# A change to a kernel

A Trainium2 kernel in raw Bass. Each change is traced through the code before it is run; then its result is given, and at the end why.

## The inputs

From the reference program:

~~~python
D_MODEL = 1024
BATCH = 1
SEQ = 256
DEPTH = 2
DEC_BATCH = 8
DEC_SEQ = 16
PAST_LEN = 128
CHUNK = 64
H_A = 4
DH_A = 64
H_B = 4
DK_B = 64
DV_B = 128
GATE_RANK = 16
GATE_TAU = 16.0
GLA_BLOCK = 64
H_C = 4
DH_C = 64
H_IDX = 4
D_IDX = 64
TOPK_MAX = 256
D_FF = 2816
SB_BLOCK = 128
DSA_BLOCK = 64
MACARON_W = 0.5
EPS = 1e-6
MIX_WIDTH = H_A * DH_A + H_B * DV_B + H_C * DH_C
IN_COLS = (H_A * DH_A, H_A * DH_A, H_A * DH_A,
           H_B * DK_B, H_B * DK_B, H_B * DV_B, H_B * DV_B, GATE_RANK,
           H_C * DH_C, DH_C, DH_C, H_IDX * D_IDX, D_IDX, H_IDX)
D_IN = sum(IN_COLS)
SPLIT_POINTS = tuple(int(v) for v in np.cumsum(IN_COLS)[:-1])
kernel_name = 'hybrid_stream_encoder_step'
_drawn_inputs = setup_inputs
def setup_inputs(seed: int = 0) -> dict:
    key = jax.random.key(seed)
    ks = jax.random.split(key, 24)
    nrm = lambda k, shape, s: jax.random.normal(k, shape, jnp.float32) * s
    return {
        'x_prompt': nrm(ks[0], (BATCH, SEQ, D_MODEL), 1.0),
        'x_sample': nrm(ks[1], (DEC_BATCH, DEC_SEQ, D_MODEL), 1.0),
        'cache_k_sb': nrm(ks[2], (DEPTH, DEC_BATCH, PAST_LEN, H_A, DH_A), 1.0),
        'cache_v_sb': nrm(ks[3], (DEPTH, DEC_BATCH, PAST_LEN, H_A, DH_A), 1.0),
        'cache_k_dsa': nrm(ks[4], (DEPTH, DEC_BATCH, PAST_LEN, DH_C), 1.0),
        'cache_v_dsa': nrm(ks[5], (DEPTH, DEC_BATCH, PAST_LEN, DH_C), 1.0),
        'cache_k_idx': nrm(ks[6], (DEPTH, DEC_BATCH, PAST_LEN, D_IDX), 1.0),
        'state_gla': nrm(ks[7], (DEPTH, DEC_BATCH, H_B, DK_B, DV_B), 0.5),
        'c_prompt': nrm(ks[8], (BATCH, D_MODEL), 1.0),
        'c_sample': nrm(ks[9], (DEC_BATCH, D_MODEL), 1.0),
        'w_ada': nrm(ks[10], (DEPTH, D_MODEL, 9 * D_MODEL), 0.5 * D_MODEL ** -0.5),
        'b_ada': nrm(ks[11], (DEPTH, 9 * D_MODEL), 0.01),
        'norm_gains': 1.0 + nrm(ks[12], (DEPTH, 6, D_MODEL), 0.05),
        'w_ffn1_in': nrm(ks[13], (DEPTH, D_MODEL, 2 * D_FF), D_MODEL ** -0.5),
        'w_ffn1_out': nrm(ks[14], (DEPTH, D_FF, D_MODEL), D_FF ** -0.5),
        'w_ffn2_in': nrm(ks[15], (DEPTH, D_MODEL, 2 * D_FF), D_MODEL ** -0.5),
        'w_ffn2_out': nrm(ks[16], (DEPTH, D_FF, D_MODEL), D_FF ** -0.5),
        'w_in': nrm(ks[17], (DEPTH, D_MODEL, D_IN), D_MODEL ** -0.5),
        'w_gla_gate': nrm(ks[18], (DEPTH, GATE_RANK, H_B * DK_B), GATE_RANK ** -0.5),
        'b_gla_gate': nrm(ks[19], (DEPTH, H_B * DK_B), 0.1),
        'gla_norm': 1.0 + nrm(ks[20], (DEPTH, H_B * DV_B), 0.05),
        'w_out': nrm(ks[21], (DEPTH, MIX_WIDTH, D_MODEL), MIX_WIDTH ** -0.5),
    }
def setup_inputs(seed=0):
    import zlib
    import numpy as np
    out = dict(_drawn_inputs(seed))
    spreads = {}
    factors = {}
    for name, (base, spread) in spreads.items():
        noise = np.random.default_rng([zlib.crc32(name.encode()), seed]).standard_normal(out[name].shape)
        drawn = base * np.exp(spread * noise) if base else spread * noise
        out[name] = __import__('jax').numpy.asarray(drawn.astype(out[name].dtype))
    for name, factor in factors.items():
        out[name] = (out[name] * factor).astype(out[name].dtype)
    return out
~~~

## The kernel

This version passes the check below. Parts that the changes do not touch are left out, as marked.

~~~python
from contextlib import ExitStack
import concourse.bass as bass
from concourse import mybir
ALU = mybir.AluOpType
ACT = mybir.ActivationFunctionType
F32 = mybir.dt.float32
F32R = mybir.dt.float32r
AX = mybir.AxisListType.X
P = 128
EPS = 1e-6
MACARON_W = 0.5
GATE_TAU = 16.0
# ... lines 13 to 18 left out
        self.sem = ctx.enter_context(nc.semaphore(name))
        self.per_layer, self.step, self.start, self.before = per_layer, step, start, before
    def credit(self, engine):
        engine.sem_inc(self.sem, self.start)
    def at(self, layer, n):
        return layer * (self.per_layer * self.step) + (n * self.step + (self.start + self.before * self.step))
def encoder_program(nc, T):
    x_prompt, x_sample = T["x_prompt"], T["x_sample"]
    _, SEQ, D = x_prompt.shape
    B, S, _ = x_sample.shape
    DEPTH, _, PAST, HA, DH = T["cache_k_sb"].shape
    HB, DK, DV = T["state_gla"].shape[2:]
    FF = T["w_ffn1_out"].shape[1]
    RANK = T["w_gla_gate"].shape[1]
    NSEQ = 1 + B
    DIN = T["w_in"].shape[2]
# ... lines 35 to 39 left out
    TT = N // P
    KD = D // P
    KF = FF // P
# ... lines 43 to 59 left out
    U_F1IN, U_F1OUT = 0, KF
    U_WIN = U_F1OUT + KF // 2
    U_WOUT = U_WIN + NU // 2
    U_F2IN = U_WOUT + KD // 2
    U_F2OUT = U_F2IN + KF
    UNITS = U_F2OUT + KF // 2
    assert UNITS % 2 == 0
    WOUT_CHUNKS = (0, 6, 2, 4)
    TILES = (2, 0, 1)
    Y_BANK = (2, 0, 4)
    PT_BANK = (6, 7, 2, 3)
# ... lines 71 to 77 stand in the diff
        def place(name, shape, dt=F32, at=None):
            size = 4
            for n in shape[1:]:
                size *= n
            size = (size + 31) // 32 * 32
            if at is None:
# ... lines 84 to 86 left out
        x = place("x", [P, TT, D])
# ... lines 88 to 99 left out
        head = w_gate_sb[0:24, 0:P]
        params_t = place("params_t", [P, P + 24])
        ident = place("ident", [P, P])
        stat = place("stat", [P, 8 * TT])
# ... lines 104 to 138 left out
        hid_hi = put("hid_hi", [P, KF, N], F32R)
        hid_lo = put("hid_lo", [P, KF, N], F32R)
# ... lines 141 to 144 left out
        put = overlay(KF * N * 4 * 2 + 3 * D * 4)
        square_out = put("square_out", [P, D])
        put = overlay(KF * N * 4)
# ... lines 148 to 153 left out
        TM = put("TM", [P, TT, TM_W])
        kc_dup = put("kc_dup", [P, N])
        ki_dup = put("ki_dup", [P, N])
        phase = NU * N * 4 + TT * TM_W * 4 + 2 * N * 4
# ... lines 158 to 206 left out
        att = put("att", [P, TT, HB * P])
# ... lines 208 to 215 left out
        ps = ctx.enter_context(nc.psum_tensor("ps", [P, 8, 512], F32))
        def sig(name, per_layer, step=1, start=0, before=0):
            return Signal(ctx, nc, name, per_layer, step, start, before)
        sem = lambda name: ctx.enter_context(nc.semaphore(name))
# ... lines 220 to 230 left out
        raw_landed = [sig(f"raw_landed{i}", UNITS // 2, 32) for i in range(2)]
        gate_cols_landed = sig("gate_cols_landed", 1, 16)
        params_landed = sig("params_landed", 1, 5 * 16)
        hi_ready = sig("hi_ready", UNITS)
        lo_ready = sig("lo_ready", UNITS, start=2)
        unit_used = sig("unit_used", UNITS, start=2)
# ... lines 237 to 239 left out
        head_landed = sig("head_landed", 1, 32, before=1)
        head_tr = sig("head_tr", 1, before=1)
# ... lines 242 to 246 left out
        silu_ready = sig("silu_ready", 2 * KF)
        hidden_ready = sig("hidden_ready", 2 * KF, start=2)
        y_done = sig("y_done", 3 * (TT - 1))
        y_left_squared = sig("y_left_squared", 3 * TT)
        y_right_gated = sig("y_right_gated", 3 * TT)
        y_left_mean = sig("y_left_mean", 3 * TT)
        y_std = sig("y_std", 3 * TT)
        x_ready = sig("x_ready", 3 * TT)
        x_std = sig("x_std", 3 * TT, before=TT)
        x_normed = sig("x_normed", 3 * TT, before=TT)
# ... lines 257 to 260 left out
        gain_folded = sig("gain_folded", 4, before=1)
# ... lines 262 to 265 left out
        head_copied = sig("head_copied", 1)
# ... lines 267 to 339 left out
        def wait_y(engine, l, nth, k):
            if k < TT - 1:
                engine.wait_ge(y_done.sem, y_done.at(l, nth * (TT - 1) + k + 1))
            else:
                engine.wait_ge(unit_used.sem, unit_used.at(l, (U_WIN, U_F2IN, UNITS)[nth]))
# ... lines 345 to 353 left out
        def _(sp):
            sp.dma_start(x[:, 2, :], x_sample.rearrange("b s d -> (b s) d")).then_inc(x_landed, 16)
            sp.dma_start(x[:, 0:2, :], x_prompt[0].rearrange("(t p) d -> p t d", p=P)).then_inc(x_landed, 16)
            def hidden_columns(w, layer, slot, i, s):
                for half in range(2):
                    src = w[layer, :, bass.ds(i * 256 + (half * FF + s * P), P)]
                    sp.dma_start(w_raw[slot][:, half * 1024:(half + 1) * 1024]
                                 .rearrange("p (k n) -> p k n", n=P),
                                 src.rearrange("(k p) n -> p k n", p=P)
                                 ).then_inc(raw_landed[slot].sem, 16)
            for nth in (-2, -1):
                for q in range(4):
                    sp.wait_ge(ada_used.sem, ada_used.at(0, 4 * nth + q - 1))
                    sp.dma_start(w_ada_sb[q % 2][:],
                                 T["w_ada"][0, q * 256:(q + 1) * 256, (nth + 2) * 1024:(nth + 3) * 1024]
# ... lines 369 to 375 stand in the diff
                    with sp.Fori(first, KF // 2) as i:
                        for s in range(2):
                            slot_free(i * 2 + (u0 + s))
                            hidden_columns(w, l, (u0 + s) % 2, i, s)
                def proj_out(w, u0, chunks):
                    def pair(i, s):
                        slot = (u0 + s) % 2
                        slot_free(i * 2 + (u0 + s))
                        for half in range(2):
                            sp.dma_start(w_raw[slot][:, half * 1024:(half + 1) * 1024],
                                         w[l, bass.ds(i * 512 + (s * 256 + half * P), P), :]
                                         ).then_inc(raw_landed[slot].sem, 16)
                    with sp.Fori(0, chunks // 4) as i:
# ... lines 389 to 392 left out
                def w_in_regular(u, s, col):
                    slot = (U_WIN + s) % 2
                    slot_free(u)
                    for half in range(2):
                        src = T["w_in"][l, half * 512:(half + 1) * 512, bass.ds(col, 256)]
                        sp.dma_start(w_raw[slot][:, half * 1024:(half + 1) * 1024]
                                     .rearrange("p (k n) -> p k n", n=256),
                                     src.rearrange("(k p) n -> p k n", p=P)).then_inc(raw_landed[slot].sem, 16)
                slot_free(1)
                hidden_columns(T["w_ffn1_in"], l, 1, 0, 1)
                ffn_in(T["w_ffn1_in"], U_F1IN, 1)
                proj_out(T["w_ffn1_out"], U_F1OUT, KF)
                slot = U_WIN % 2
                slot_free(U_WIN)
                first = w_raw[slot][:].rearrange("p (k n) -> p k n", n=256)
                rows = lambda a, b: T["w_in"][l, :, a:b].rearrange("(k p) n -> p k n", p=P)
                sp.dma_start(first[:, :, 0:128], rows(C_KV, C_KV + 128)).then_inc(raw_landed[slot].sem, 16)
                sp.dma_start(first[:, :, 128:196], rows(C_KI, C_KI + 68)).then_inc(raw_landed[slot].sem, 16)
                sp.dma_start(first[:, :, 196:256], rows(C_GB - 28, C_GB + 32)).then_inc(gate_cols_landed.sem, 16)
                w_in_regular(U_WIN + 1, 1, C_QI)
                w_in_regular(U_WIN + 2, 2, C_QC)
                with sp.Fori(0, 4) as i:
# ... lines 415 to 417 left out
                for u, chunk in enumerate(WOUT_CHUNKS):
                    slot = (U_WOUT + u) % 2
                    slot_free(U_WOUT + u)
                    for half in range(2):
                        row = (chunk + half) * P
                        sp.dma_start(w_raw[slot][:, half * 1024:(half + 1) * 1024],
# ... lines 424 to 433 stand in the diff
        @block.gpsimd
        def _(pool):
            def keep_where(t, pattern, base, channel, compare, fill):
                pool.affine_select(out=t, in_=t, compare_op=compare, fill=fill, base=base,
                                   pattern=pattern, channel_multiplier=channel)
                pool.drain()
            def load_head(layer):
                pool.dma_start(head[0:16, :], T["b_ada"][layer, 0:2 * D].rearrange("(r p) -> r p", p=P)).then_inc(head_landed.sem, 16)
                pool.dma_start(head[16:24, :], T["norm_gains"][layer, 0].rearrange("(r p) -> r p", p=P)).then_inc(head_landed.sem, 16)
            load_head(0)
            pool.memset(ident[:], 0.0)
            pool.drain()
            keep_where(ident[:], [[-1, P]], 0, 1, ALU.not_equal, 1.0)
# ... lines 447 to 476 left out
            pool.affine_select(out=sb_mask_c[:, 0:16], in_=sb_mask_c[:, 0:16], compare_op=ALU.is_ge, fill=1.0,
                               base=15, pattern=[[0, 16]], channel_multiplier=-1)
            pool.drain()
            pool.sem_inc(consts_ready, 1)
            def first_split(layer, u):
# ... lines 482 to 488 stand in the diff
                pool.wait_ge(gate_mm.sem, gate_mm.at(l, 0))
                pass_gate()
                for dst, src in (
                    (params[0:72, :], T["b_ada"][l].rearrange("(r p) -> r p", p=P)),
                    (params[72:120, :], T["norm_gains"][l].rearrange("g (r p) -> (g r) p", p=P)),
                    (params[120:124, :], T["gla_norm"][l].rearrange("(r p) -> r p", p=P)),
                    (params[124:126, :], T["b_gla_gate"][l].rearrange("(r p) -> r p", p=P)),
# ... lines 496 to 504 stand in the diff
                        pass_gate()
                        pool.dma_start(w_ada_sb[q % 2][:],
                                       T["w_ada"][layer, q * 256:(q + 1) * 256, bass.ds(component * 1024, 1024)]
                                       .rearrange("(k p) n -> p k n", p=P)).then_inc(ada_landed[q % 2].sem, 16)
                ada_component(0, l, 2)
                with pool.Fori(1, ADA_LAST1 + 1) as i:
                    ada_component(i, l, i + 2)
                pool.wait_ge(ada_used.sem, ada_used.at(l, 4 * ADA_F2))
                pass_gate()
                pool.dma_start(k_sb_raw[:],
                               T["cache_k_sb"][l].rearrange("b p h d -> p b (h d)")).then_inc(k_cache_landed.sem, 16)
                for half in range(2):
                    pool.dma_start(kc_raw[:, :, half, :],
                                   T["cache_k_dsa"][l].rearrange("b p d -> p b d")).then_inc(k_cache_landed.sem, 16)
                    pool.dma_start(ki_raw[:, :, half, :],
                                   T["cache_k_idx"][l].rearrange("b p d -> p b d")).then_inc(k_cache_landed.sem, 16)
                first_split(l, U_WIN)
                pool.wait_ge(act_ready.sem, act_ready.at(l, 2 * KD))
                pass_gate()
                for half in range(2):
                    pool.dma_start(vc_past[:, :, half, :],
                                   T["cache_v_dsa"][l].rearrange("b p d -> p b d")).then_inc(v_cache_landed[0].sem, 16)
# ... lines 527 to 543 left out
                pass_gate()
                pool.dma_start(va_past[:], T["cache_v_sb"][l].rearrange("b p h d -> p b (h d)")).then_inc(v_cache_landed[1].sem, 16)
# ... lines 546 to 559 left out
                pass_gate()
                for c in range(2):
                    pool.dma_start(gstate[:, :, c, :],
                                   T["state_gla"][l, :, 2 * c:2 * c + 2].rearrange("b h k v -> (h k) b v")
                                   ).then_inc(gstate_landed.sem, 16)
                for name, col, width in (("k_sb", TM_KA, 256), ("v_sb", TM_VA, 256), ("k_dsa", TM_KV, 64),
                                         ("v_dsa", TM_KV + 64, 64), ("k_idx", TM_KI, 64)):
                    dst = T[f"new_{name}_p"][l, 0]
                    dst = dst.rearrange("(t p) h d -> p t (h d)", p=P) if width == 256 else dst.rearrange("(t p) d -> p t d", p=P)
                    pool.dma_start(dst, TM[:, 0:2, col:col + width]).then_inc(rows_stored.sem, 16)
                    dst = T[f"new_{name}_s"][l]
# ... lines 571 to 573 left out
                pass_gate()
                for c in range(2):
                    pool.dma_start(T["new_gla_p"][l, 0, 2 * c:2 * c + 2].rearrange("h k v -> (h k) v"),
                                   states[:, NBP - 1, c, :]).then_inc(states_stored.sem, 16)
                    pool.dma_start(T["new_gla_s"][l, :, 2 * c:2 * c + 2].rearrange("b h k v -> (h k) b v"),
                                   gstate_new[:, :, c, :]).then_inc(states_stored.sem, 16)
                for h in range(HB):
                    if h == 0:
                        pool.wait_ge(silu_r_ready.sem, silu_r_ready.at(l, 1))
                    pool.wait_ge(gla_copied.sem, gla_copied.at(l, h + 1))
                    pool.tensor_tensor(gla_out[:, h, :], gla_out[:, h, :], U[:, RB + h, :], ALU.mult).then_inc(gla_gated.sem, 1)
                pool.wait_ge(kt_tr.sem, kt_tr.at(l, 8))
# ... lines 586 to 594 stand in the diff
        def _(act):
            u_even.credit(act)
            ada_rows_ready.credit(act)
            act.wait_ge(c_zeroed, 1)
            act.dma_start(c_rows[0:1, :], T["c_prompt"]).then_inc(c_landed, 16)
            act.dma_start(c_rows[1:NSEQ, :], T["c_sample"]).then_inc(c_landed, 16)
# ... lines 601 to 609 left out
                act.wait_ge(ada_tr.sem, ada_tr.at(l, nth))
                act.activation(ada_rows[:], ps[:, bank, 0:256], ACT.Copy).then_inc(ada_rows_ready.sem, 1)
            act.wait_ge(x_landed, 32)
            for k in range(TT):
                sum_x(k)
            ada(0, -2, 0)
# ... lines 616 to 622 stand in the diff
                    act.activation(w_hi[slot][:], w_raw[slot][:], ACT.Copy).then_inc(hi_ready.sem, 1)
                def split_hi_in_loop(j, u):
                    slot = u % 2
                    act.wait_ge(raw_landed[slot].sem, raw_landed[slot].at(l, 0) + (j * 16 + (u // 2 + 1) * 32))
                    act.wait_ge(unit_used.sem, unit_used.at(l, 0) + (j + (u - 1)))
                    act.activation(w_hi[slot][:], w_raw[slot][:], ACT.Copy).then_inc(hi_ready.sem, 1)
                def modulate(nth):
                    act.wait_ge(gain_folded.sem, gain_folded.at(l, nth))
# ... lines 631 to 635 left out
                def sum_y(nth, k):
                    wait_y(act, l, nth, k)
                    act.activation(square_out[:, 0:512], y_half(TILES[k], 0), ACT.Square, scale=float(D) ** -0.5,
                                   accum_out=st(k, LEFT_SUM)).then_inc(y_left_squared.sem, 1)
                    act.wait_ge(y_right_gated.sem, y_right_gated.at(l, TT * nth + k + 1))
                    act.activation(square_out[:, 512:1024], y_half(TILES[k], 1), ACT.Square, scale=float(D) ** -0.5,
                                   accum_out=st(k, RIGHT_SUM))
                    act.drain()
                    act.wait_ge(y_left_mean.sem, y_left_mean.at(l, TT * nth + k + 1))
                    act.activation(st(k, Y_STD), st(k, RIGHT_SUM), ACT.Sqrt, bias=st(k, LEFT_MEAN)).then_inc(y_std.sem, 1)
                def sum_new_x(nth, k):
# ... lines 647 to 652 stand in the diff
                        act.wait_ge(gate_cols_landed.sem, gate_cols_landed.at(l, 1))
                    split_hi(u, u % 2)
                    sum_y(nth, 1)
                    sum_y(nth, 2)
                    sum_new_x(nth, 1)
                    sum_new_x(nth, 2)
                def hidden(u0, h0, j, s):
                    split_hi_in_loop(j, u0 + s + 1)
                    if s == 3:
                        return
                    finish(u0, h0, j, s)
                def finish(u0, h0, j, s):
                    act.wait_ge(unit_used.sem, unit_used.at(l, u0 + s + 1) + j)
                    act.wait_ge(hidden_ready.sem, hidden_ready.at(l, h0 + s - 1) + j)
                    act.activation(silu_g[:, s % 2, :], ps[:, 2 * (s % 2), 0:N], ACT.Silu).then_inc(silu_ready.sem, 1)
                def four_hidden(u0, h0, j, nth):
                    for s in range(4):
                        hidden(u0, h0, j, s)
                    ada(l, nth)
                    finish(u0, h0, j, 3)
                def proj_out(u0, units, ahead=True):
                    with act.Fori(0, (units - 1) // 2) as i:
# ... lines 675 to 680 left out
                with act.Fori(0, ADA_LAST1) as i:
                    four_hidden(U_F1IN, 0, i * 4, i)
                hidden(U_F1IN, 0, KF - 2, 0)
                split_hi(U_F1OUT, U_F1OUT % 2)
                ada(l, ADA_LAST1)
                finish(U_F1IN, 0, KF - 2, 1)
                proj_out(U_F1OUT, KF // 2, ahead=False)
                renorm(0, U_WIN)
                modulate(1)
                def w_in_unit(n):
                    split_hi(U_WIN + n + 1, (U_WIN + n + 1) % 2)
                    act.wait_ge(unit_used.sem, unit_used.at(l, U_WIN + n + 1))
# ... lines 693 to 739 left out
                for c in range(2):
                    act.activation(cumdecay[:, c, :], ps[:, 4 + c, 0:N], ACT.Abs, bias=params_t[:, 124 + c:125 + c])
# ... lines 742 to 752 left out
                for t in range(TT):
# ... lines 754 to 788 left out
                for h in range(HB):
# ... lines 790 to 793 left out
                    gain = params_t[:, 120 + h:121 + h]
# ... lines 795 to 799 left out
                for h in range(HB):
                    act.wait_ge(gla_f32.sem, gla_f32.at(l, h + 1))
                    act.activation(act_hi[:, 2 + h, :], gla_out[:, h, :], ACT.Copy).then_inc(gla_hi.sem, 1)
                for u in range(U_WOUT + 2, U_F2IN):
                    split_hi(u, u % 2)
# ... lines 805 to 815 stand in the diff
        def _(dve):
            for free_slots in (lo_ready, hidden_ready, u_odd, idx_summed, mod_ready):
                free_slots.credit(dve)
            dve.memset(small[:], EPS)
            dve.memset(c_rows[:], 0.0).then_inc(c_zeroed, 1)
            dve.wait_ge(cT_mm, 1)
            dve.tensor_copy(silu_cT[:], ps[:, 0, 0:KD * 32].rearrange("p (f n) -> p f n", n=32)).then_inc(cT_ready, 1)
            dve.wait_ge(head_tr.sem, head_tr.at(0, 0))
            dve.tensor_copy(params_t[:, P:P + 24], ps[:, 1, 384:408]).then_inc(head_ready, 1)
# ... lines 825 to 829 left out
            for k in range(TT):
                dve.wait_ge(x_std.sem, x_std.at(0, k + 1 - TT))
                norm_x(k)
            def ada(l, nth, component, bias_at, bank=7):
                dve.wait_ge(ada_tr.sem, ada_tr.at(l, nth + 1))
                dst = mod[:, bass.ds(component, 1), :, :].rearrange("p a (q j) s -> p (a q) j s", j=2)
                bias = params_t[:, bass.ds(bias_at, 8)].rearrange("p (q j) -> p q j", j=2)
# ... lines 837 to 841 left out
            def fold_gain(component, gain_at):
                norm, role = component // 3, component % 3
                m = mod[:, component, :, :]
                gain = params_t[:, gain_at:gain_at + KD].unsqueeze(2).broadcast_to([P, KD, NSEQ])
                if role == 1:
                    return dve.scalar_tensor_tensor(out=m, in0=m, scalar=1.0, in1=gain, op0=ALU.add, op1=ALU.mult)
                return dve.scalar_tensor_tensor(out=m, in0=m, scalar=1.0 if norm == 1 else MACARON_W, in1=gain,
                                                op0=ALU.mult, op1=ALU.mult)
            ada(0, -2, 0, P, 1)
            ada(0, -1, 1, P + 8, 1)
            dve.drain()
            fold_gain(1, P + 16).then_inc(gain_folded.sem, 1)
            dve.wait_ge(const_mm, 1)
# ... lines 855 to 861 stand in the diff
                def modulate_samples(nth):
                    dve.wait_ge(sample_tr.sem, sample_tr.at(l, nth))
                    tok = own_tok[2].rearrange("p (f b t) -> p f b t", f=KD, t=S)
                    dve.tensor_tensor(tok, ps[:, 4:6, :].rearrange("p a n -> p (a n)").rearrange("p (f b t) -> p f b t", f=KD, t=S),
                                      per_seq(3 * nth + 1), ALU.mult)
# ... lines 867 to 883 left out
                def gate_y(nth, k):
                    tile = TILES[k]
                    gate = gate_tok[:, tile // 2, :]
                    wait_y(dve, l, nth, k)
                    dve.tensor_tensor(own_tok[tile][:, 512:1024], y_half(tile, 1), gate[:, 512:1024], ALU.mult).then_inc(y_right_gated.sem, 1)
                    dve.wait_ge(y_left_squared.sem, y_left_squared.at(l, TT * nth + k + 1))
                    dve.tensor_scalar(st(k, LEFT_MEAN), st(k, LEFT_SUM), EPS, None, ALU.add).then_inc(y_left_mean.sem, 1)
                    dve.tensor_tensor(own_tok[tile][:, 0:512], y_half(tile, 0), gate[:, 0:512], ALU.mult)
                    dve.wait_ge(y_std.sem, y_std.at(l, TT * nth + k + 1))
                    dve.reciprocal(st(k, Y_RSTD), st(k, Y_STD))
                    dve.drain()
                    dve.scalar_tensor_tensor(out=x[:, tile, :], in0=own_tok[tile], scalar=st(k, Y_RSTD), in1=x[:, tile, :],
                                             op0=ALU.mult, op1=ALU.add).then_inc(x_ready.sem, 1)
                def norm_new_x(nth, k):
# ... lines 898 to 903 stand in the diff
                    gate_y(nth, 2)
                    norm_new_x(nth, 1)
                    norm_new_x(nth, 2)
                def spread_gate(nth):
                    dve.drain()
# ... lines 909 to 913 left out
                def hidden(u0, h0, j, s):
                    split_lo(j + (u0 + s + 1), (u0 + s + 1) % 2)
                    dve.wait_ge(silu_ready.sem, silu_ready.at(l, h0 + s + 1) + j)
                    dve.tensor_tensor(hid_f32[:], silu_g[:, s % 2, :], ps[:, 2 * (s % 2) + 1, 0:N], ALU.mult)
                    dve.drain()
                    chunk = bass.ds(j + s, 1)
                    one = hid_f32[:].rearrange("p (a n) -> p a n", a=1)
                    dve.tensor_copy(hid_hi[:, chunk, :], one)
                    dve.drain()
                    dve.tensor_tensor(hid_lo[:, chunk, :], one, hid_hi[:, chunk, :].bitcast(F32), ALU.subtract).then_inc(hidden_ready.sem, 1)
                    dve.drain()
                def four_hidden(u0, h0, j, nth, component, bias_at):
                    for s in range(4):
                        hidden(u0, h0, j, s)
                    ada(l, nth, component, bias_at)
                def proj_out(u0, units, nth):
                    with dve.Fori(0, (units - 3) // 2) as i:
# ... lines 931 to 940 left out
                dve.tensor_copy(params_t[:, 0:P], ps[:, 1, 0:P]).then_inc(params_ready.sem, 1)
                dve.drain()
                split_prompts(0)
                with dve.Fori(0, ADA_LAST1) as i:
                    four_hidden(U_F1IN, 0, i * 4, i, i + 2, i * 8 + 16)
                dve.drain()
                for component in (2, 4, 5):
                    ins = fold_gain(component, 72 + KD * (component // 3 * 2 + (component % 3 == 2)))
                ins.then_inc(gain_folded.sem, 1)
                for s in range(2):
                    hidden(U_F1IN, 0, KF - 2, s)
                ada(l, ADA_LAST1, 7, 56)
                dve.drain()
                fold_gain(7, 72 + KD * 4).then_inc(gain_folded.sem, 1)
                proj_out(U_F1OUT, KF // 2, 0)
# ... lines 956 to 959 left out
                def w_in_unit(n):
                    split_lo(U_WIN + n + 1, (U_WIN + n + 1) % 2)
                    dve.wait_ge(unit_used.sem, unit_used.at(l, U_WIN + n + 1))
# ... lines 963 to 1004 left out
                for c in range(2):
                    ins = dve.tensor_scalar(gate_low[c], ps[:, 4 + c, 0:N], params_t[:, 124 + c:125 + c], 0.0, ALU.add, ALU.min)
# ... lines 1007 to 1051 left out
                for t in range(TT):
# ... lines 1053 to 1155 left out
                dve.wait_ge(states_stored.sem, states_stored.at(l, 4))
                split_lo(U_WOUT + 2, (U_WOUT + 2) % 2)
                spread_gate(1)
                read_gate(1, 0)
                read_gate(1, 1)
                split_lo(U_WOUT + 3, (U_WOUT + 3) % 2)
# ... lines 1162 to 1181 stand in the diff
        def _(pe):
            for never_zero in (unit_used, ada_used, ada_tr, params_tr, kt_tr, gate_mm):
                never_zero.credit(pe)
            pe.wait_ge(ident_ready, 1)
            pe.wait_ge(silu_c_ready, 1)
            for f in range(KD):
                m = pe.transpose(ps[:, 0, 32 * f:32 * f + 32], c_rows[:, f * P:(f + 1) * P], ident[0:32, 0:32])
            m.then_inc(cT_mm, 1)
            pe.wait_ge(head_landed.sem, head_landed.at(0, 0))
            pe.matmul(ps[:, 1, 384:408], head, ident[0:24, 0:24], start=True, stop=True).then_inc(head_tr.sem, 1)
            def transpose_samples():
                for f in range(KD):
                    m = pe.transpose(ps[:, 4 + f // 4, (f % 4) * P:(f % 4 + 1) * P], own_tok[2][:, f * P:(f + 1) * P], ident[:])
                m.then_inc(sample_tr.sem, 1)
            def transpose_prompts(t, chunks):
                for f in chunks:
                    m = pe.transpose(prompt_chunk(f)[:, t * P:(t + 1) * P], own_tok[t][:, f * P:(f + 1) * P], ident[:])
                return m
            for k, tile in enumerate(TILES):
                pe.wait_ge(x_normed.sem, x_normed.at(0, k + 1 - TT))
# ... lines 1202 to 1223 left out
            def ada_transpose(l, nth, bank=7):
                pe.wait_ge(ada_rows_ready.sem, ada_rows_ready.at(l, nth + 1))
                pe.wait_ge(mod_ready.sem, mod_ready.at(l, nth))
                for j in range(2):
                    m = pe.transpose(ps[:, bank, j * P:(j + 1) * P], ada_rows[:, j * P:(j + 1) * P], ident[:])
                m.then_inc(ada_tr.sem, 1)
            for nth in (-2, -1):
                for q in range(4):
                    ada_quarter(0, nth, q, 0)
                ada_transpose(0, nth, 1)
            pe.wait_ge(mod_ready.sem, mod_ready.at(0, 0))
# ... lines 1235 to 1241 stand in the diff
                    pe.matmul(out, w, a, start=first, stop=False)
                    pe.matmul(out, w, al, start=False, stop=False)
                    return pe.matmul(out, wl, a, start=False, stop=last)
                def column_tiles(bank, slot, ats, stride, nth):
                    for f in range(KD):
                        pe.wait_ge(act_ready.sem, act_ready.at(l, nth * KD + f + 1))
# ... lines 1248 to 1252 left out
                def hidden(u0, h0, norm, j, s):
                    split_ready(j + (u0 + s))
                    pe.wait_ge(hidden_ready.sem, hidden_ready.at(l, h0 + s - 1) + j)
                    column_tiles(2 * (s % 2), (u0 + s) % 2, (0, 1024), P, norm).then_inc(unit_used.sem, 1)
                def four_hidden(u0, h0, norm, j, nth):
                    hidden(u0, h0, norm, j, 0)
                    ada_quarter(l, nth, 0)
                    hidden(u0, h0, norm, j, 1)
                    ada_quarter(l, nth, 1)
                    ada_quarter(l, nth, 2)
                    hidden(u0, h0, norm, j, 2)
                    ada_quarter(l, nth, 3)
                    hidden(u0, h0, norm, j, 3)
                    ada_transpose(l, nth)
                def tile_products(slot, tile, src_hi, src_lo, chunk, kc, first, last):
# ... lines 1268 to 1271 left out
                        pe.matmul(y_half(tile, half), a, w_hi[slot][:, cols[half]], start=first, stop=False)
                    for half in range(2):
                        pe.matmul(y_half(tile, half), al, w_hi[slot][:, cols[half]], start=False, stop=False)
                    for half in range(2):
                        m = pe.matmul(y_half(tile, half), a, w_lo[slot][:, cols[half]], start=False, stop=last)
                    return m
                def gates_to_tokens(nth, n):
                    if n == 0:
                        pe.wait_ge(gain_folded.sem, gain_folded.at(l, (2, 2, 4)[nth]))
                    else:
                        pe.wait_ge(gate_read.sem, gate_read.at(l, 2 * nth + 1))
                        pe.wait_ge(gate_spread.sem, gate_spread.at(l, nth + 1))
                    for f in range(KD):
                        rows = mod[:, 3 * nth + 2, f, 0:1].broadcast_to([P, P]) if n == 0 else spare_tok[:, f * P:(f + 1) * P]
                        m = pe.transpose(ps[:, 6 + f // 4, (f % 4) * P:(f % 4 + 1) * P], rows, ident[:])
                    m.then_inc(gate_tr.sem, 1)
                def last_two(u, chunks, src_hi, src_lo, nth, ready):
                    def products(n, k):
                        for kc in range(2):
                            m = tile_products((u + n) % 2, TILES[k], src_hi, src_lo, chunks[n] + kc, kc, False, n == 1 and kc == 1)
                        return m
                    ready(0)
                    split_ready(u)
                    products(0, 0)
                    products(0, 1)
                    ready(1)
                    split_ready(u + 1)
# ... lines 1299 to 1304 stand in the diff
                    pe.wait_ge(x_normed.sem, x_normed.at(l, TT * nth + 2))
                    transpose_prompts(0, range(KD))
                    pe.wait_ge(x_normed.sem, x_normed.at(l, TT * nth + 3))
                    for g in range(4):
                        transpose_prompts(1, (2 * g, 2 * g + 1)).then_inc(prompt_tr.sem, 1)
                def proj_out(u0, units, h0, nth):
                    split_ready(u0)
                    for n, tile in enumerate((2, 1, 0)):
                        pe.wait_ge(hidden_ready.sem, hidden_ready.at(l, h0 + KF - 2 + n))
                        for kc in range(2):
                            m = tile_products(u0 % 2, tile, hid_hi, hid_lo, kc, kc, kc == 0, False)
                    m.then_inc(unit_used.sem, 1)
                    gates_to_tokens(nth, 0)
                    for u in range(1, units - 2):
# ... lines 1319 to 1322 left out
                        m.then_inc(unit_used.sem, 1)
# ... lines 1324 to 1326 left out
                pe.transpose(ps[:, 1, 0:P], params[:], ident[:]).then_inc(params_tr.sem, 1)
                with pe.Fori(0, ADA_LAST1) as i:
                    four_hidden(U_F1IN, 0, 0, i * 4, i)
                for s in range(2):
                    ada_quarter(l, ADA_LAST1, 2 * s)
                    ada_quarter(l, ADA_LAST1, 2 * s + 1)
                    hidden(U_F1IN, 0, 0, KF - 2, s)
                ada_transpose(l, ADA_LAST1)
                proj_out(U_F1OUT, KF // 2, 0, 0)
                def w_in_unit(n):
# ... lines 1337 to 1339 left out
                    column_tiles(2 * (n % 2), (U_WIN + n) % 2, (0, P), 256, 1).then_inc(unit_used.sem, 1)
                def keys_T(phase_no):
                    pe.wait_ge(k_cache_landed.sem, k_cache_landed.at(l, 5))
                    for g in range(4):
# ... lines 1344 to 1347 left out
                        for j in range(4):
# ... lines 1349 to 1353 left out
                            m = pe.transpose(ps[:, bank, j * P:(j + 1) * P], src, ident[:])
# ... lines 1355 to 1374 left out
                def attend_tail(phase_no, w, sw, wT, swT, v_prompt, v_past, v_new, per_pair):
                    for h in range(HA):
                        pe.wait_ge(weights_ready.sem, weights_ready.at(l, 5 * phase_no + h + 1))
                        for j in range(3):
                            m = pe.transpose(ps[:, 4 + h, j * P:(j + 1) * P], w[:, h, j * P:(j + 1) * P], ident[:])
                        m.then_inc(wt_tr.sem, 1)
                    pe.wait_ge(weights_ready.sem, weights_ready.at(l, 5 * phase_no + 5))
                    for i in range(PAIRS):
                        m = pe.transpose(ps[:, 2, i * P:(i + 1) * P], sw[:, i, 0:PAST], ident[:])
                    m.then_inc(wt_tr.sem, 1)
                    for i in range(PAIRS):
                        m = pe.matmul(ps[32 * i:32 * i + 32, 3, 0:P], sw[:, i, PAST:NK], ident[:], start=True, stop=True)
# ... lines 1387 to 1413 left out
                for t in range(TT):
                    for j, tile in enumerate((KV, KI)):
                        at = (t % 2) * 256 + j * P
                        m = pe.transpose(ps[:, 4 + t // 2, at:at + P], U[:, tile, t * P:(t + 1) * P], ident[:])
# ... lines 1418 to 1453 left out
                for n in range(2 * TT):
# ... lines 1455 to 1458 left out
                    for j, tile in enumerate(TM_TILES[4 * g:4 * g + 4]):
                        m = pe.transpose(ps[:, n % 4, j * P:(j + 1) * P], U[:, tile, t * P:(t + 1) * P], ident[:])
                    m.then_inc(tm_tr.sem, 1)
                pe.wait_ge(tm_act.sem, tm_act.at(l, TT))
                pe.wait_ge(tm_dve.sem, tm_dve.at(l, TT))
# ... lines 1464 to 1484 left out
                for t in range(TT):
                    for c in range(2):
                        m = pe.transpose(ps[:, 2 + t // 2, (t % 2 * 2 + c) * P:(t % 2 * 2 + c + 1) * P], k_out[:, c, t * P:(t + 1) * P], ident[:])
# ... lines 1488 to 1511 left out
                for c in range(2):
                    for t in range(TT):
# ... lines 1514 to 1544 left out
                for u, chunk in enumerate(WOUT_CHUNKS[0:2]):
                    split_ready(U_WOUT + u)
                    for kc in range(2):
                        for tile in TILES:
                            m = tile_products((U_WOUT + u) % 2, tile, act_hi, act_lo, chunk + kc, kc, u == 0 and kc == 0, False)
                    m.then_inc(unit_used.sem, 1)
                    gates_to_tokens(1, u)
# ... lines 1552 to 1565 stand in the diff
        'w_in', 'w_gla_gate', 'b_gla_gate', 'gla_norm', 'w_out']
_OUTS = [('y_prompt', (1, 256, 1024)), ('y_sample', (8, 16, 1024)),
         ('new_k_sb_p', (2, 1, 256, 4, 64)), ('new_v_sb_p', (2, 1, 256, 4, 64)),
         ('new_k_dsa_p', (2, 1, 256, 64)), ('new_v_dsa_p', (2, 1, 256, 64)), ('new_k_idx_p', (2, 1, 256, 64)),
         ('new_gla_p', (2, 1, 4, 64, 128)),
         ('new_k_sb_s', (2, 8, 16, 4, 64)), ('new_v_sb_s', (2, 8, 16, 4, 64)),
# ... lines 1572 to 1589 left out
~~~

## The check

Each version is built for the chip and then run in the instruction-level simulator with its race detector on. The run must end, and the outputs must be finite and agree with the reference within bounds. A version can fail by a data race, a semaphore race, a deadlock, NaN or inf, wrong values, a read of memory that it has not written, or a refusal by the build. The simulator fills memory that was never written with NaN and refuses most reads of bytes that still belong to an earlier tile. The race detector takes semaphore waits and drains, with what follows from them, as order. Queue order serves between TensorE's matmuls and transposes, except in the row-tile case below; on another engine it does not order a compute instruction's write after an earlier compute instruction's read, whatever the distance. It also counts as data races, when nothing orders them, two engines on one PSUM bank and 32-partition quadrant, reads included; two matmuls from different row tiles of one tiling mode into one bank and quadrant; and two Pool instructions in which different Q7 cores both read or both write the same 16 partitions, the cores being counted from each operand's start partition. A wait on an engine's compute instruction covers its earlier compute instructions. Most reads of SBUF or PSUM bytes last written under another tensor's name are refused, padding included.

## Change 1, to the kernel above

~~~diff
--- before.py
+++ after.py
@@ -71,7 +71,7 @@
     N_ADA = 9
     ADA_LAST1, ADA_F2 = 5, 6
     assert DEPTH == 2
-    NEXT = DEPTH - 1
+    LAST = DEPTH - 1
     with ExitStack() as ctx:
         base = (nc.sbuf_base + 63) // 64 * 64
         cursor = [base]
@@ -369,7 +369,7 @@
                                  .rearrange("(k p) n -> p k n", p=P)).then_inc(first_ada_landed[q % 2], 16)
                 if nth == -2:
                     hidden_columns(T["w_ffn1_in"], 0, 0, 0, 0)
-            with sp.Fori(0, DEPTH) as l:
+            for l in range(DEPTH):
                 def slot_free(u):
                     sp.wait_ge(lo_ready.sem, lo_ready.at(l, u - 1))
                 def ffn_in(w, u0, first=0):
@@ -424,10 +424,11 @@
                                      T["w_out"][l, row:row + P, :]).then_inc(raw_landed[slot].sem, 16)
                 ffn_in(T["w_ffn2_in"], U_F2IN)
                 proj_out(T["w_ffn2_out"], U_F2OUT, KF)
-                slot_free(UNITS)
-                hidden_columns(T["w_ffn1_in"], NEXT, 0, 0, 0)
+                if l < LAST:
+                    slot_free(UNITS)
+                    hidden_columns(T["w_ffn1_in"], l + 1, 0, 0, 0)
             for k, tile in enumerate(TILES):
-                sp.wait_ge(x_ready.sem, x_ready.at(DEPTH - 1, 2 * TT + k + 1))
+                sp.wait_ge(x_ready.sem, x_ready.at(LAST, 2 * TT + k + 1))
                 dst = T["y_prompt"][0, tile * P:(tile + 1) * P, :] if tile < 2 else T["y_sample"].rearrange("b s d -> (b s) d")
                 sp.dma_start(dst, x[:, tile, :]).then_inc(y_stored, 16)
             sp.wait_ge(y_stored, 16 * TT)
@@ -482,7 +483,7 @@
                 pool.wait_ge(hi_ready.sem, hi_ready.at(layer, u + 1))
                 pool.tensor_tensor(w_lo[u % 2][:], w_raw[u % 2][:], w_hi[u % 2][:].bitcast(F32), ALU.subtract).then_inc(first_lo.sem, 1)
             first_split(0, 0)
-            with pool.Fori(0, DEPTH) as l:
+            for l in range(DEPTH):
                 def pass_gate():
                     pool.sem_inc(pool_gates, 1)
                 pool.wait_ge(params_tr.sem, params_tr.at(l, 0))
@@ -496,9 +497,10 @@
                     (w_gate_sb[GB_ROW:GB_ROW + RANK, :], T["w_gla_gate"][l]),
                 ):
                     pool.dma_start(dst, src).then_inc(params_landed.sem, 16)
-                pool.wait_ge(head_tr.sem, head_tr.at(l, 0))
-                pass_gate()
-                load_head(NEXT)
+                if l < LAST:
+                    pool.wait_ge(head_tr.sem, head_tr.at(l, 0))
+                    pass_gate()
+                    load_head(l + 1)
                 def ada_component(nth, layer, component, quarters=range(4)):
                     for q in quarters:
                         pool.wait_ge(ada_used.sem, ada_used.at(l, nth * 4 + (q - 1)))
@@ -586,9 +588,10 @@
                 ada_component(ADA_F2, l, 8, (0, 1))
                 first_split(l, U_F2IN)
                 ada_component(ADA_F2, l, 8, (2, 3))
-                with pool.Fori(0, 2) as i:
-                    ada_component(i + (ADA_F2 + 1), NEXT, i)
-                first_split(l, UNITS)
+                if l < LAST:
+                    with pool.Fori(0, 2) as i:
+                        ada_component(i + (ADA_F2 + 1), l + 1, i)
+                    first_split(l, UNITS)
             pool.wait_ge(rows_stored.sem, rows_stored.at(DEPTH, 0))
             pool.wait_ge(states_stored.sem, states_stored.at(DEPTH, 0))
         @block.scalar
@@ -616,7 +619,7 @@
             act.wait_ge(raw_landed[0].sem, raw_landed[0].at(0, 0) + 32)
             act.activation(w_hi[0][:], w_raw[0][:], ACT.Copy).then_inc(hi_ready.sem, 1)
             ada(0, -1, 0)
-            with act.Fori(0, DEPTH) as l:
+            for l in range(DEPTH):
                 def split_hi(u, slot):
                     act.wait_ge(raw_landed[slot].sem, raw_landed[slot].at(l, 0) + (u // 2 + 1) * 32)
                     act.wait_ge(unit_used.sem, unit_used.at(l, 0) + (u - 1))
@@ -647,6 +650,10 @@
                     act.wait_ge(x_ready.sem, x_ready.at(l, TT * nth + k + 1))
                     sum_x(k)
                 def renorm(nth, u):
+                    if u == UNITS and l == LAST:
+                        for k in range(TT):
+                            sum_y(nth, k)
+                        return
                     sum_y(nth, 0)
                     sum_new_x(nth, 0)
                     if nth == 0:
@@ -805,11 +812,13 @@
                 renorm(1, U_F2IN)
                 modulate(2)
                 four_hidden(U_F2IN, KF, 0, ADA_F2)
-                with act.Fori(0, 2) as i:
-                    four_hidden(U_F2IN, KF, i * 4 + 4, i + (ADA_F2 + 1))
-                with act.Fori(0, (KF - 12) // 2) as i:
+                if l < LAST:
+                    with act.Fori(0, 2) as i:
+                        four_hidden(U_F2IN, KF, i * 4 + 4, i + (ADA_F2 + 1))
+                plain = KF - 12 if l < LAST else KF - 4
+                with act.Fori(0, plain // 2) as i:
                     for s in range(2):
-                        hidden(U_F2IN, KF, i * 2 + 12, s)
+                        hidden(U_F2IN, KF, i * 2 + (KF - plain), s)
                 proj_out(U_F2OUT, KF // 2, ahead=False)
                 renorm(2, UNITS)
         @block.vector
@@ -855,7 +864,7 @@
             dve.tensor_copy(sb_mask[:], ps[:, 0, 384:416])
             dve.tensor_copy(own_step[:], ps[:, 0, 416:448]).then_inc(masks_ready, 1)
             dve.drain()
-            with dve.Fori(0, DEPTH) as l:
+            for l in range(DEPTH):
                 def split_lo(g, slot):
                     dve.wait_ge(hi_ready.sem, hi_ready.at(l, 1) + g)
                     dve.tensor_tensor(w_lo[slot][:], w_raw[slot][:], w_hi[slot][:].bitcast(F32), ALU.subtract).then_inc(lo_ready.sem, 1)
@@ -898,6 +907,10 @@
                     dve.wait_ge(x_std.sem, x_std.at(l, TT * nth + k + 1))
                     norm_x(k)
                 def renorm(nth):
+                    if nth == 2 and l == LAST:
+                        for k in range(TT):
+                            gate_y(nth, k)
+                        return
                     gate_y(nth, 0)
                     norm_new_x(nth, 0)
                     gate_y(nth, 1)
@@ -1162,20 +1175,23 @@
                 renorm(1)
                 modulate_samples(2)
                 split_samples()
-                dve.wait_ge(head_tr.sem, head_tr.at(l, 1))
-                dve.tensor_copy(params_t[:, P:P + 24], ps[:, 1, 0:24]).then_inc(head_copied.sem, 1)
-                dve.drain()
+                if l < LAST:
+                    dve.wait_ge(head_tr.sem, head_tr.at(l, 1))
+                    dve.tensor_copy(params_t[:, P:P + 24], ps[:, 1, 0:24]).then_inc(head_copied.sem, 1)
+                    dve.drain()
                 split_prompts(2)
                 four_hidden(U_F2IN, KF, 0, ADA_F2, 8, 64)
                 dve.drain()
                 fold_gain(8, 72 + KD * 5).then_inc(gain_folded.sem, 1)
-                with dve.Fori(0, 2) as i:
-                    four_hidden(U_F2IN, KF, i * 4 + 4, i + (ADA_F2 + 1), i, i * 8 + P)
-                dve.drain()
-                fold_gain(1, P + 16).then_inc(gain_folded.sem, 1)
-                with dve.Fori(0, (KF - 12) // 2) as i:
+                if l < LAST:
+                    with dve.Fori(0, 2) as i:
+                        four_hidden(U_F2IN, KF, i * 4 + 4, i + (ADA_F2 + 1), i, i * 8 + P)
+                    dve.drain()
+                    fold_gain(1, P + 16).then_inc(gain_folded.sem, 1)
+                plain = KF - 12 if l < LAST else KF - 4
+                with dve.Fori(0, plain // 2) as i:
                     for s in range(2):
-                        hidden(U_F2IN, KF, i * 2 + 12, s)
+                        hidden(U_F2IN, KF, i * 2 + (KF - plain), s)
                 proj_out(U_F2OUT, KF // 2, 2)
                 renorm(2)
         @block.tensor
@@ -1235,7 +1251,7 @@
             pe.wait_ge(consts_ready, 1)
             pe.matmul(ps[:, 0, 384:416], spread[0:32, :], sb_mask_c[:], start=True, stop=True)
             pe.matmul(ps[:, 0, 416:448], spread[0:32, :], ident[0:32, 0:32], start=True, stop=True).then_inc(const_mm, 1)
-            with pe.Fori(0, DEPTH) as l:
+            for l in range(DEPTH):
                 def split_ready(g):
                     pe.wait_ge(lo_ready.sem, lo_ready.at(l, 1) + g)
                 def three_products(out, w, wl, a, al, first, last):
@@ -1299,6 +1315,9 @@
                     products(1, 0).then_inc(y_done.sem, 1)
                     products(0, 2).then_inc(unit_used.sem, 1)
                     products(1, 1).then_inc(y_done.sem, 1)
+                    if nth == 2 and l == LAST:
+                        products(1, 2).then_inc(unit_used.sem, 1)
+                        return
                     pe.wait_ge(x_normed.sem, x_normed.at(l, TT * nth + 1))
                     transpose_samples()
                     products(1, 2).then_inc(unit_used.sem, 1)
@@ -1552,14 +1571,17 @@
                 def gla_ready(n):
                     pe.wait_ge(gla_lo.sem, gla_lo.at(l, WOUT_CHUNKS[2 + n]))
                 last_two(U_WOUT + 2, WOUT_CHUNKS[2:4], act_hi, act_lo, 1, gla_ready)
-                pe.wait_ge(head_landed.sem, head_landed.at(l, 1))
-                pe.matmul(ps[:, 1, 0:24], head, ident[0:24, 0:24], start=True, stop=True).then_inc(head_tr.sem, 1)
+                if l < LAST:
+                    pe.wait_ge(head_landed.sem, head_landed.at(l, 1))
+                    pe.matmul(ps[:, 1, 0:24], head, ident[0:24, 0:24], start=True, stop=True).then_inc(head_tr.sem, 1)
                 four_hidden(U_F2IN, KF, 2, 0, ADA_F2)
-                with pe.Fori(0, 2) as i:
-                    four_hidden(U_F2IN, KF, 2, i * 4 + 4, i + (ADA_F2 + 1))
-                with pe.Fori(0, (KF - 12) // 2) as i:
+                if l < LAST:
+                    with pe.Fori(0, 2) as i:
+                        four_hidden(U_F2IN, KF, 2, i * 4 + 4, i + (ADA_F2 + 1))
+                plain = KF - 12 if l < LAST else KF - 4
+                with pe.Fori(0, plain // 2) as i:
                     for s in range(2):
-                        hidden(U_F2IN, KF, 2, i * 2 + 12, s)
+                        hidden(U_F2IN, KF, 2, i * 2 + (KF - plain), s)
                 proj_out(U_F2OUT, KF // 2, KF, 2)
 _INS = ['x_prompt', 'x_sample', 'cache_k_sb', 'cache_v_sb', 'cache_k_dsa', 'cache_v_dsa', 'cache_k_idx', 'state_gla',
         'c_prompt', 'c_sample', 'w_ada', 'b_ada', 'norm_gains', 'w_ffn1_in', 'w_ffn1_out', 'w_ffn2_in', 'w_ffn2_out',
~~~

### Trace

1. Hunks in order, alterations only.
 - `NEXT` becomes `LAST = DEPTH - 1`, value 1.
 - SP: the `Fori` over layers becomes a Python loop. The prefetch of unit 0 into `w_raw[0]` (two DMAs on `raw_landed[0]`) runs only for l=0. The output wait uses `LAST`.
 - Pool: Python loop. `load_head` with its `head_tr` wait and gate, the two next-layer components in `w_ada_sb`, and `first_split(l, UNITS)` (`w_lo[0]`, `first_lo`) run only for l=0.
 - ACT: Python loop. `renorm(2, UNITS)` in layer 1 only sums y. Two `four_hidden` trips are dropped in layer 1 and the plain loop is longer.
 - DVE: Python loop. `renorm(2)` in layer 1 only gates y. The head copy (bank 1, `head_copied`), two `four_hidden` trips and `fold_gain(1, P + 16)` with its `gain_folded` increment run only for l=0. The plain loop is longer.
 - PE: Python loop. `last_two` for norm 2 returns early in layer 1 without transposes. The head matmul (`head_tr`) and two `four_hidden` trips run only for l=0. The plain loop is longer.

2. Python integers in place of the loop register. Forms such as `T["w_in"][l, :, a:b]`, `w[layer, :, bass.ds(...)]` and `bass.ds(component * 1024, 1024)` receive constants or inner-loop values. `l + 1` is at most 1, inside DEPTH 2. `at(l, n)` becomes a plain number where `n` is one. The closures such as `slot_free` and `split_hi` are redefined on each trip and are called within it, so `l` is the current layer. Nothing out of bounds here.

3. Unit coverage of the second FFN. D_FF 2816 gives KF = 22. In layer 0, `plain` = 10: units 0-3, then 4-11 by two trips, then 5 trips from 12: 12..21. In layer 1, `plain` = 18: units 0-3, then 9 trips `i * 2 + 4`: first 4, 5; middle (i=4) 12, 13; last (i=8) 20, 21. ACT, DVE and PE agree, and SP's `ffn_in(…, U_F2IN)` loads all 22 in both layers. Slot parity: the offset 4 is even, as 12 was, so `(u0 + s) % 2` names the same slot. ACT's `s == 3` special case is not met in the plain loop, and its `finish` handles each. PE banks `2 * (s % 2)` alternate as before. This closes.

4. Prefetch of unit UNITS. Does the last layer still need it? In layer 1, SP skips two DMAs, ACT skips `split_hi(UNITS, 0)` because `renorm` returns first, and Pool skips `first_split`, which waits on `hi_ready.at(layer, UNITS + 1)`. All three go together. Their consumer is the next layer's unit 0, which does not exist after layer 1. Closed for the printed consumers.

5. Adaptive quarters. Per layer there are nth 0..ADA_LAST1 = 5 (six), ADA_F2 = 6, and 7, 8: nine, matching `N_ADA` = 9. In layer 1 the trips 7 and 8 disappear from Pool (DMA), PE (`ada_quarter`, `ada_transpose`), ACT (`ada`) and DVE (`ada`) alike. Nothing printed after them in layer 1 waits on `ada_used`, `ada_tr` or `mod_ready` at those counts. Components 0 and 1 of `mod` belong to the next layer only. Closed.

6. Head. In layer 1, the loading, PE transposition and DVE copy are all removed. `head_tr.at(1, 0)` was Pool's wait for the layer-1 load and is skipped with it. `head_landed.at(0, 1)` = 32 + 32 = 64 in layer 0 is met by `load_head(0)` and `load_head(1)`. No waiter on `head_copied` is printed, so a wait on it cannot be counted here.

7. End of layer 1, norm 2. PE `last_two` does `products(1, 2).then_inc(unit_used.sem, 1)` and returns. `wait_y(…, 2, 2)` waits for `unit_used.at(l, UNITS)`, which that increment supplies. ACT's `sum_y` waits on `y_right_gated`, then `y_left_mean`; DVE's `gate_y` gives the first before waiting for `y_left_squared`, which ACT has already given. For k = 0, 1, 2 the alternation is unbroken. SP's final waits are `x_ready.at(1, 7..9)`, given by `gate_y`. The skipped transposes, x sums and norms fed only a next layer. Closed.

8. `gain_folded`. Is every wait in layer 1 still reachable after `fold_gain(1, P + 16).then_inc(gain_folded.sem, 1)` is skipped? The signal is `sig("gain_folded", 4, before=1)`, with step 1 and start 0, so `at(l, n)` = 4l + n + 1.
 - Before the loop: one increment, value 1.
 - Layer 0: `ins.then_inc` after components 2, 4, 5 gives 2; component 7 gives 3; component 8 gives 4; component 1 gives 5.
 - Layer 1: components 2, 4, 5 give 6; component 7 gives 7; component 8 gives 8; component 1 is skipped. Final value 8.
 The constant 4 per layer equals the four printed increments, so no fifth can hide in a left-out line while the original loop's counts stay consistent.

9. Waiters on it. ACT `modulate(nth)` waits `at(1, nth)`: 5, 6, 7 for nth 0, 1, 2; all reached. PE `gates_to_tokens(nth, 0)` waits `gain_folded.at(l, (2, 2, 4)[nth])`. For nth 0 and 1 in layer 1 that is 7, reached. For nth 2 in layer 0 it is 5, reached by the component 1 fold. For nth 2 in layer 1 it is 4 + 4 + 1 = 9, against a final value of 8.

10. Is that wait executed? Layer 1 ends on PE with `proj_out(U_F2OUT, KF // 2, KF, 2)`, whose body calls `gates_to_tokens(nth, 0)` unconditionally after unit U_F2OUT, with nth = 2 and n = 0. The diff does not touch the tuple `(2, 2, 4)`. The gate itself needs only component 8, the third fold of the layer, but the wait asks for the fourth. `credit` is not called for `gain_folded`, and DVE after `fold_gain(8, …)` has only `hidden`, `proj_out` and `renorm`. The added semaphore count cannot come from a next layer either.

11. Effect. PE stops before the gate transposes and the remaining down-projection units. It never gives `unit_used` for them, so ACT, DVE (both in `proj_out` or `renorm(2)`) and SP (`slot_free`, then `x_ready`) stop too. The run cannot end.

12. Could a race come first? Layer 0 keeps its instructions and waits. In layer 1, before the stuck wait, the removed items are the head copy and the two ada trips. The head matmul's write of bank 1 is removed together with DVE's read of it. `ps` bank 7 loses its ada transposes in the same way. No removed wait was seen to protect a remaining access: `split_prompts(2)` on DVE still precedes the first hidden product through `act_ready`.

13. Weighing. The unreachable `gain_folded` value 9 is certain on every schedule. An unseen `head_copied` waiter could only add a second block of the same kind. The forecast is a deadlock in layer 1 at the start of the second FFN's output projection.

Verdict before the run: it deadlocks (chance of passing: 2 in 100).

### Result

The version deadlocked.

~~~text
DeadlockException: Deadlock detected!
simulate(): machine quiescent with 42 timeline(s) still parked — deadlock:
  core 0 I-10751: parked on SemWait { wait: SyncWait { sync_type: semaphore, id: 144, ant_name: Some("gain_folded"), wait_mode: sem_ge_imm, wait_value: Some(9), wait_reg: None }, receive_overhead_ns: 29 }
  core 0 I-10
~~~

## Trying a fix

Steps 9 and 10 found this fault: the message's `gain_folded` wait for 9 is PE's `at(1, 4)` in `gates_to_tokens`, against a final count of 8. The gate reads only component 8, so the third fold, `at(l, 3)`, is the count to wait for.

~~~diff
--- before.py
+++ after.py
@@ -1294,5 +1294,5 @@
                 def gates_to_tokens(nth, n):
                     if n == 0:
-                        pe.wait_ge(gain_folded.sem, gain_folded.at(l, (2, 2, 4)[nth]))
+                        pe.wait_ge(gain_folded.sem, gain_folded.at(l, (2, 2, 3)[nth]))
                     else:
                         pe.wait_ge(gate_read.sem, gate_read.at(l, 2 * nth + 1))
~~~

The wait becomes 4 in layer 0 and 8 in layer 1, both reached. The later fold in layer 0 follows the third on DVE, across a drain. PE has already waited for all `hidden_ready` counts of the FFN, which cover DVE's last read of bank 7. The risk left is an unprinted waiter on `first_lo` or `head_copied` after this point that expected the removed increments; that keeps the chance below certainty. Chance of passing: 80 in 100.

The patched version passed the check.

The run confirms that every wait on the check's path is now met, with no race reported; the patched version was not run on a chip. It cures the fault and keeps the whole of change 1. Layer 0's gate transposes no longer wait on `gain_folded` for the component 1 fold, which they do not read. By "third fold" the tries mean the third increment: components 2, 4 and 5 share one. No unprinted waiter on `first_lo` or `head_copied` blocked the run.

## Why change 1 failed

A wait for at least a count can pass only if the increments that still run add up to it. In the kernel before the change, the component 1 fold ran in both layers and supplied the last increment that PE's gate wait asked for, one more than its data needed. The rule comes from the code's counts. A chip would hang too: the Trainium skill's "Debugging Trainium Hangs" names an unsatisfiable set of semaphore waits as a usual cause.

The trace in hindsight. The forecast was right. Step 9 decided it, on the final count from step 8, and step 10 showed that the wait is executed. Recounted, their numbers hold. Step 12's list of what layer 1 loses before the stuck wait is short: Pool's `load_head` with its `head_tr` wait and the component 1 fold with the drain before it go too, as the diff shows; the forecast does not rest on that list. Step 12 also rested partly on left-out lines: the link from `split_prompts(2)` through `act_ready` is only partly printed. Step 6 left open whether a left-out line waits on `head_copied`. The patched version keeps the removals of steps 6 and 12 and differs only in the waited count, so for the check they hold; the failing run alone would not have settled them.

To carry over. When a last loop trip is specialised and a producer's increment is dropped, recompute every remaining wait on that semaphore for that trip, including a wait placed one increment later than its data needs.
